# A change to a kernel

A Trainium2 kernel in raw Bass. Each change is traced through the code before it is run; then its result is given, and at the end why.

## The inputs

From the reference program:

~~~python
D_MODEL = 2048
BATCH = 1
SEQ = 256
DEPTH = 1
PLE_DIM = 256
EPS = 1e-6
GM_CHUNK = 128
GM_GROUP_DIM = 128
GM_GROUPS = D_MODEL // 256
GM_WIDTH = GM_GROUPS * GM_GROUP_DIM
DN_HEAD_DIM = 128
DN_HEADS = D_MODEL // DN_HEAD_DIM
DN_WIDTH = DN_HEADS * DN_HEAD_DIM
DN_CONV = 4
DN_CHUNK = 64
D_FF = ((-(-(8 * D_MODEL) // 3) + 255) // 256) * 256
IN_SIZES = (2 * GM_WIDTH, 3 * DN_WIDTH, DN_WIDTH, DN_HEADS, DN_HEADS, 2 * D_MODEL)
IN_WIDTH = sum(IN_SIZES)
IN_SPLIT_POINTS = tuple(int(c) for c in np.cumsum(IN_SIZES)[:-1])
kernel_name = "hybrid_gmlp_gated_deltanet_block"
~~~

The reference program's inputs, by name, type and shape:

~~~text
x: float32 [1, 256, 2048]
p: float32 [1, 1, 256, 256]
norm_mix: float32 [1, 2048]
w_in: float32 [1, 2048, 14368]
gm_v_norm: float32 [1, 1024]
gm_w_s: float32 [1, 8, 128, 128]
gm_b_s: float32 [1, 8, 128]
dn_conv_w: float32 [1, 4, 6144]
dn_a_log: float32 [1, 16]
dn_dt_bias: float32 [1, 16]
dn_out_norm: float32 [1, 128]
w_branch_a: float32 [1, 1024, 2048]
w_branch_b: float32 [1, 2048, 2048]
w_out: float32 [1, 2048, 2048]
norm_ffn: float32 [1, 2048]
w_gate_up: float32 [1, 2048, 11264]
w_down: float32 [1, 5632, 2048]
ple_norm: float32 [1, 2048]
w_ple_gate: float32 [1, 2048, 2048]
w_ple_proj: float32 [1, 256, 2048]
norm_final: float32 [2048]
~~~

## The kernel

This version passes the check below. Parts that the changes do not touch are left out, as marked.

~~~python
import numpy as np
import concourse.bass as bass
from concourse import mybir
F32 = mybir.dt.float32
F32R = mybir.dt.float32r
ACT = mybir.ActivationFunctionType
ALU = mybir.AluOpType
ds = bass.ds
P = 128
SEQ = 256
D = 2048
TILES = SEQ // P
# ... lines 13 to 21 left out
COLS = 256
WIDE = 512
HALF_K = 4
# ... lines 25 to 34 left out
NB = D // COLS
FB = FF // COLS
# ... lines 37 to 59 left out
def build(nc, win, wba, wa, wb, wo, wgu, wd, wpg, wpp, xT_d, pT_d, cols_d, hv_d, gmw_d, gmb_d, out_d):
# ... lines 61 to 63 left out
    def at(name, shape, dt, offset=None):
        size = int(np.prod(shape[1:])) * 4
        if offset is None:
# ... lines 67 to 71 left out
    raw = at("raw", [P, RING, HALF_K, COLS], F32)
    whi = at("whi", [P, RING, HALF_K, COLS], F32R)
    wlo = at("wlo", [P, RING, HALF_K, COLS], F32R)
# ... lines 75 to 104 left out
    vg = shared("vg", [P, TILES, GM], F32, 16)
# ... lines 106 to 128 left out
    ones = at("ones", [P, P], F32)
    R = at("R", [P, SEQ], F32)
    Rt = at("Rt", [P, SEQ], F32)
    hv = at("hv", [48, 3], F32)
    tok = at("tok", [P, 5, TILES, HEADS], F32)
    selg = at("selg", [48, GROUP], F32)
    length = at("length", [P, 3, 8], F32)
    rcol = at("rcol", [P, TILES], F32)
    vsum = at("vsum", [P, 2, TILES], F32)
    vrms = at("vrms", [P, TILES], F32)
# ... lines 139 to 144 left out
    acc = [nc.alloc_psum_tensor(f"acc{n}", [P, 2, WIDE], F32) for n in range(2)]
    ps = [nc.alloc_psum_tensor(f"ps{n}", [P, 2, WIDE], F32) for n in range(2)]
    psf = [x[:].rearrange("p a n -> p (a n)") for x in ps]
# ... lines 148 to 151 left out
    psv = [heads(x, SEQ) for x in psf]
    psq = [heads(x, P) for x in psf]
# ... lines 154 to 161 left out
    ba_out, rcol_out, rcol_done = sem("ba_out"), sem("rcol_out"), sem("rcol_done")
# ... lines 163 to 167 left out
    qk_sq, sel_done, g_out = sem("qk_sq"), sem("sel_done"), sem("g_out")
# ... lines 169 to 193 left out
    def load_half(sp, src, row, h, n):
        if not (isinstance(h, int) and h < RING):
            sp.wait_ge(lo_done, h - RING + 1)
        sp.dma_start(raw[:, n % RING], src[ds(row, P), :].rearrange("p (k n) -> p k n", k=HALF_K)).then_inc(raw_in[n % RING], 16)
    def split_hi(act, phase, i, n):
        h, s = half_of(phase, i, n + LEAD), (n + LEAD) % RING
        if isinstance(h, int) and h >= TOTAL:
            return
        act.wait_ge(raw_in[s], i * (16 * PER[phase] // RING) + 16 * (H0[phase] // RING + (n + LEAD) // RING + 1))
        if not (isinstance(h, int) and h < RING):
            act.wait_ge(half_used, h - RING + 1)
        nc.scalar.activation(whi[:, s], raw[:, s], ACT.Copy).then_inc(hi_done, 1)
    def split_lo(dve, phase, i, n):
        h, s = half_of(phase, i, n + LEAD), (n + LEAD) % RING
        if isinstance(h, int) and h >= TOTAL:
# ... lines 209 to 217 left out
    def use_half(pe, phase, i, n, buf, first, last, h, x, rows=False):
        s = n % RING
        pe.wait_ge(lo_done, half_of(phase, i, n) + 1)
        for kt in range(WIDE_K if rows else HALF_K):
            if rows:
                k = WIDE_K * h + kt
                begin, end = first and kt == 0, last and kt == WIDE_K - 1
                for m in range(TILES):
# ... lines 226 to 229 left out
                    mm = nc.tensor.matmul(o, xl, whi_w[:, s, kt], start=False, stop=end, skip_group_check=True)
            else:
                begin, end = first and kt == 0, last and kt == HALF_K - 1
                for m in range(2):
                    mm = products(acc[buf][:, m], s, kt, m, x, HALF_K * h + kt, begin, end)
        mm.then_inc(half_used, 1)
    def acc_free(pe, phase, i, buf, n):
        u = use_of(phase, i, buf, n)
        if not (isinstance(u, int) and u == 0):
# ... lines 239 to 251 left out
    with nc.Block() as block:
# ... lines 253 to 308 left out
        def _(pool):
# ... lines 310 to 313 left out
            g.memset(ones[:], 1.0).then_inc(consts_made, 1)
# ... lines 315 to 369 left out
            g.affine_select(out=gmw[:], in_=gmw[:], compare_op=ALU.is_ge, fill=0.0, base=0,
                            pattern=[[0, GMT], [1, P]], channel_multiplier=-1).then_inc(gm_masked, 1)
            def residual(n):
                s = res[n]
                pool.wait_ge(sq_summed, n + 1)
                g.memset(sqsum[:], 0.0).then_inc(s["added"], 1)
                pool.wait_ge(s["added"], 1)
                with pool.Fori(0, 2) as i:
                    for q in range(4):
                        pool.wait_ge(s["sq"], 4 * i + q + 1)
                        g.tensor_tensor(sqsum[:], sqsum[:], piece(t[1], q % 2), ALU.add).then_inc(s["added"], 1)
                        pool.wait_ge(s["added"], 4 * i + q + 2)
            residual(0)
            with pool.Fori(0, FB // 2) as i:
                for j in range(2):
                    pool.wait_ge(ff_silu, 2 * i + j + 1)
                    g.tensor_tensor(piece(t[1], j), piece(t[0], j), over(R[:], 2), ALU.mult).then_inc(ff_gate, 1)
            residual(1)
            pool.wait_ge(sq_summed, 3)
            chain(g.memset(sqsum[:], 0.0), v0 + 1)
            def final_gain(q):
                pool.wait_ge(ple_sq, q + 1)
                if q < NB - 1:
                    g.tensor_tensor(sqsum[:], sqsum[:], piece(t[1], q % 2), ALU.add).then_inc(sq_added, 1)
                g.tensor_tensor(tiles(xT, q), tiles(xT, q), bc(cols[:, C_FIN + 2 * q:C_FIN + 2 * q + 2], SEQ), ALU.mult).then_inc(ple_gain, 1)
                if q < NB - 1:
                    pool.wait_ge(sq_added, 9 + q)
            for q in range(NB):
                if q < NB - 1:
                    pool.wait_ge(ple_sig, q + 1)
                    if q == 0:
                        pool.wait_ge(pw_done, NB)
                    g.tensor_tensor(piece(t[0], q % 2), piece(t[0], q % 2), tiles(pw, q), ALU.mult).then_inc(ple_prod, 1)
                if q > 0:
                    final_gain(q - 1)
            final_gain(NB - 1)
            pool.wait_ge(r_done, 4)
            pool.wait_ge(ple_gain, 8)
            for c in range(6, 8):
                g.tensor_tensor(xT[:, 2 * c:2 * c + 2], xT[:, 2 * c:2 * c + 2], over(R[:], 2), ALU.mult).then_inc(out_pool, 1)
        @block.tensor
        def _(pe):
            mm = nc.tensor.matmul
            def gemm(phase, i, n0, halves, buf, use, x, rows=False, after=None):
                acc_free(pe, phase, i, buf, use)
                for n in range(halves):
                    use_half(pe, phase, i, n0 + n, buf, n == 0, n == halves - 1, n, x, rows)
                    if after and n in after:
                        after[n]()
            def sum_squares(n):
                for k in range(2):
                    last = mm(psf[0][:, 0:SEQ], ones[:], sqsum[:, k], start=(k == 0), stop=(k == 1))
                last.then_inc(sq_summed, 1)
            def beta_a():
                pe.wait_ge(wba_scaled, 1)
                for k in range(KD):
                    last = mm(psf[1][0:48, 0:SEQ], wba_sb[:, k], xT[:, k], start=(k == 0), stop=(k == KD - 1))
                last.then_inc(ba_out, 1)
                pe.wait_ge(r_done, 1)
                for m in range(TILES):
                    last = mm(psf[0][:, COLS + m:COLS + m + 1], R[0:1, m * P:(m + 1) * P], ones[0:1, 0:1], start=True, stop=True)
                last.then_inc(rcol_out, 1)
            def tok_columns():
                pe.wait_ge(ba_act, 5)
                pe.wait_ge(ba_dve, 7)
                pe.wait_ge(rcol_done, 1)
                for m in range(TILES):
                    last = nc.tensor.transpose(psf[1][:, m * 80:m * 80 + 80], bg[:, m * P:(m + 1) * P], ident[0:80, 0:80])
                last.then_inc(tok_T, 1)
            def first_sum():
                pe.wait_ge(sq_added, 8)
                sum_squares(0)
            pe.wait_ge(consts_made, 6)
            def x_part(c):
                return lambda: pe.wait_ge(x0_lo, c + 1)
            x_part(0)()
            def tok_tile(ap, h, m):
                return ap[:, h, m * P:(m + 1) * P]
            def columns(src, n, signal):
                for h in range(GROUP):
                    for m in range(TILES):
                        c = 8 * n + 2 * h + m
                        last = mm(psf[0][:, c:c + 1], tok_tile(src, h, m), ones[:, 0:1], start=True, stop=True)
                last.then_inc(signal, 1)
            def rows(src, signal):
                for b in range(2):
                    last = mm(ps[0][:, b], ones[:], piece(src, b).rearrange("p h n -> p (h n)"), start=True, stop=True)
                last.then_inc(signal, 1)
            def k_columns(g):
                pe.wait_ge(qk_sq, 2 * g + 1)
                columns(t[1], 1, qk_len)
            def k_rows(g):
                pe.wait_ge(k_diag_done, g + 1)
                rows(t[1], k_rows_out)
            def q_columns(g):
                pe.wait_ge(qk_sq, 2 * g + 2)
                pe.wait_ge(ps_free, g + 1)
                columns(t[0], 0, qk_len)
            def g_rows(g):
                if isinstance(g, int):
                    pe.wait_ge(ps_free, 1)
                else:
                    pe.wait_ge(qkT_done, g)
                pe.wait_ge(sel_done, g + 1)
                for h in range(GROUP):
                    last = mm(psv[1][:, h], selg[32:48, h:h + 1].to_broadcast([16, P]), bg[32:48, :], start=True, stop=True)
                last.then_inc(g_out, 1)
            def gram_m(g):
                if isinstance(g, int):
                    pe.wait_ge(g_copied, 1)
                else:
                    pe.wait_ge(o_gained, g)
                    pe.wait_ge(delta_act, 3 * g)
                pe.wait_ge(k_normed, g + 1)
                for m in range(TILES):
                    for h in range(GROUP):
                        last = mm(psq[1][:, 4 * m + h], tok_tile(kn, h, m), tok_tile(kn, h, m), start=True, stop=True)
                last.then_inc(gram_m_out, 1)
            def transpose_k(g):
                pe.wait_ge(negm_done, g + 1)
                for m in range(TILES):
# ... lines 491 to 493 left out
            def gram_q(g):
                pe.wait_ge(conv_silu, 2 * g + 2)
                pe.wait_ge(k_scaled, 2 * g + 2)
                for m in range(TILES):
                    for h in range(GROUP):
                        last = mm(psq[1][:, 4 * m + h], tok_tile(kn, h, m), tok_tile(conv[0], h, m), start=True, stop=True)
                last.then_inc(gram_q_out, 1)
            def q_gram_columns(g):
                gram_q(g)
                q_columns(g)
            def last_rows(d):
                return NGROUPS if isinstance(d, int) else d + 2
            def transpose_v(d):
# ... lines 507 to 509 left out
                for m in range(TILES):
# ... lines 511 to 514 left out
            def merge32_a(d):
# ... lines 516 to 518 left out
                for a, (top, low) in enumerate(PAIRS):
                    for x in range(8):
                        last = mm(ps[0][top:top + 32, a, 32 * x:32 * x + 32], negm[low:low + 32, x, top:top + 32],
                                  diagT[low:low + 32, x], start=True, stop=True)
                last.then_inc(merge_out, 1)
            def merge32_b(d):
                pe.wait_ge(merge_act, 5 * d + 2)
                pe.wait_ge(diag_turned, d + 1)
                pe.wait_ge(v_scaled, 2 * d + 2)
                carry_wait(pe)
                for a, (top, low) in enumerate(PAIRS):
                    for x in range(8):
                        last = mm(ps[1][top:top + 32, a, 32 * x:32 * x + 32], diag[top:top + 32, x],
                                  p32[top:top + 32, x], start=True, stop=True)
                for x in range(8):
                    last = mm(ps[1][32:64, 0, 256 + 32 * x:288 + 32 * x], p32[0:32, x], diag[0:32, x], start=True, stop=True)
                last.then_inc(merge_out, 1)
            def merge64_a(d):
                pe.wait_ge(invT_placed, 4 * d + 4)
                pe.wait_ge(merge_dve, 4 * d + 2)
                pe.wait_ge(merge_act, 5 * d + 5)
                carry_wait(pe)
                for x in range(8):
                    last = mm(ps[0][0:64, 0, 64 * x:64 * x + 64], negm[64:128, x, 0:64], invT[64:128, x, 64:128], start=True, stop=True)
                last.then_inc(merge_out, 1)
            def merge64_b(d):
                pe.wait_ge(merge_dve, 4 * d + 3)
                carry_wait(pe)
                for x in range(8):
                    last = mm(ps[0][0:64, 1, 64 * x:64 * x + 64], inv[0:64, x, 0:64], p64[:, x], start=True, stop=True)
                last.then_inc(merge_out, 1)
            def first_tile(d):
                pe.wait_ge(merge_dve, 4 * d + 4)
                for h in range(GROUP):
                    last = mm(psq[1][:, h], invT[:, h], vbeta[:, h], start=True, stop=True)
                last.then_inc(delta_out, 1)
                for h in range(GROUP):
                    last = mm(psq[1][:, 4 + h], kbeg[:, h], invT[:, 4 + h], start=True, stop=True)
                last.then_inc(delta_out, 1)
            def carry(d):
                pe.wait_ge(delta_act, 3 * d + 1)
                for h in range(GROUP):
                    last = mm(psq[0][:, h], ktail[:, h], vnew[:, h], start=True, stop=True)
                last.then_inc(delta_out, 1)
            def second_tile(d):
                pe.wait_ge(delta_dve, 2 * d + 2)
                for h in range(GROUP):
                    mm(psq[0][:, 4 + h], invT[:, 4 + h], vbeta[:, 4 + h], start=True, stop=False)
                    last = mm(psq[0][:, 4 + h], nwT[:, h], state[:, h], start=False, stop=True)
                last.then_inc(delta_out, 1)
            def outputs(d):
                pe.wait_ge(delta_act, 3 * d + 2)
                pe.wait_ge(qdec_done, d + 1)
                for h in range(GROUP):
                    mm(psv[1][:, h, 0:P], vnew[:, h], qkT[:, h], start=True, stop=True)
                    mm(psv[1][:, h, P:SEQ], vnew[:, 4 + h], qkT[:, 4 + h], start=True, stop=False)
                    last = mm(psv[1][:, h, P:SEQ], state[:, h], qdec[:, h], start=False, stop=True)
                last.then_inc(delta_out, 1)
            def o_columns(d, g=None):
                pe.wait_ge(delta_act, 3 * d + 3)
                if g is not None:
                    pe.wait_ge(k_normed, g + 1)
                columns(t[2], 2, o_len)
            def o_row(d):
                pe.wait_ge(o_diag, d + 1)
# ... lines 584 to 591 stand in the diff
                    if n0 <= n < n0 + width:
                        steps.setdefault(n - n0, []).append(lambda: f(*a))
                if d is not None:
                    for n, f in FINISH.items():
                        put(n, f, d)
# ... lines 597 to 604 stand in the diff
            def group(g, d, extra={}):
                for p in range(6):
                    after = {n: (lambda fs: lambda: [f() for f in fs])(fs) for n, fs in stages(d, g, p * HID, HID).items()}
                    for n, f in extra.items():
                        if p * HID <= n < (p + 1) * HID:
# ... lines 610 to 616 stand in the diff
                pe.wait_ge(v_normed, TILES)
                pe.wait_ge(gm_masked, 1)
                pe.wait_ge(ps_free, NGROUPS + 1)
                for x in range(GMT):
                    for m in range(TILES):
                        last = mm(psv[x // 4][:, x % 4, m * P:(m + 1) * P], vg[:, m, x * P:(x + 1) * P], gmw[:, x], start=True, stop=True)
                last.then_inc(sv_out, 1)
            for p in range(2):
                last_steps = {n: (lambda fs: lambda: [f() for f in fs])(fs) for n, fs in stages(NGROUPS - 1, None, p * HWIDE, HWIDE).items()}
                gemm("uv", 0, p * HWIDE, HWIDE, p, 0, ax, rows=True, after=last_steps)
            for p in range(4):
                gemm("uv", 0, 2 * HWIDE + p * HID, HID, p % 2, 1 + p // 2, ax, after={0: spatial} if p == 3 else None)
            with pe.Fori(0, 2) as i:
                for b in range(4):
                    gemm("z", i, b * HID, HID, b % 2, b // 2, ax)
            with pe.Fori(0, NB // 2) as i:
                for b in range(2):
                    gemm("mix", i, MIX * b, HID, 0, 2 * b, ax)
                    gemm("mix", i, MIX * b + HID, HID, 1, 2 * b, ax)
                    pe.wait_ge(ya_lo, 2)
                    gemm("mix", i, MIX * b + 2 * HID, HGM, 0, 2 * b + 1, ya)
                    pe.wait_ge(yb_lo, NB)
                    gemm("mix", i, MIX * b + 2 * HID + HGM, HID, 1, 2 * b + 1, yb)
            def operand_ready(done, last):
                return lambda: pe.wait_ge(done, last)
            pe.wait_ge(mix_lo, 6)
            for b in range(4):
                gemm("out", 0, b * HID, HID, b % 2, b // 2, mx, after={2: operand_ready(mix_lo, 8)} if b == 0 else None)
            with pe.Fori(1, 2) as i:
                for b in range(4):
                    gemm("out", i, b * HID, HID, b % 2, b // 2, mx)
            def next_sum(n):
                def f():
                    pe.wait_ge(res[n]["added"], 9)
                    if n == 1:
                        pe.wait_ge(pw_done, NB)
                    sum_squares(n + 1)
                return f
            pe.wait_ge(res[0]["lo"], 6)
            first = {0: {2: operand_ready(res[0]["lo"], 8)}, 1: {0: next_sum(0)}}
            for b in range(4):
                gemm("ffn", 0, b * HID, HID, b % 2, b // 2, ax, after=first.get(b))
            with pe.Fori(1, FB // 2) as i:
                for b in range(4):
                    gemm("ffn", i, b * HID, HID, b % 2, b // 2, ax)
            pe.wait_ge(ff_lo, FB - 2)
            for b in range(4):
                gemm("down", 0, b * HFF, HFF, b % 2, b // 2, fx, after={HFF - 2: operand_ready(ff_lo, FB)} if b == 0 else None)
            with pe.Fori(1, 2) as i:
                for b in range(4):
                    gemm("down", i, b * HFF, HFF, b % 2, b // 2, fx)
            pe.wait_ge(p_lo, 1)
            for n in range(PER["proj"]):
                pe.wait_ge(lo_done, half_of("proj", 0, n) + 1)
                for c in range(2):
                    if n % 2 == 0:
                        acc_free(pe, "proj", 0, c, n // 2)
# ... lines 674 to 692 left out
            for k in range(2):
                mm(psf[0][:, 0:SEQ], ones[:], sqsum[:, k], start=(k == 0), stop=False)
            pe.wait_ge(ple_sq, NB)
            for k in range(2):
                last = mm(psf[0][:, 0:SEQ], ones[:], t[1][:, 2 + k], start=False, stop=(k == 1))
            last.then_inc(sq_summed, 1)
        @block.scalar
        def _(act):
# ... lines 701 to 704 left out
            def root(n):
                act.wait_ge(mean_inv, 2 * n + 2)
                f(R[:], Rt[:], ACT.Sqrt).then_inc(r_done, 1)
# ... lines 708 to 710 left out
            def pre_part(p, g):
                if not (isinstance(g, int) and g == 0 and p < 2):
# ... lines 713 to 735 left out
            def silu_k(g):
                silu_qk(1, 0, g)
            def silu_q(g):
                silu_qk(0, 1, g)
            def k_root(d):
                act.wait_ge(k_inv, d + 1)
                f(length[:, 1], length[:, 1], ACT.Sqrt).then_inc(k_rooted, 1)
            def g_exp(d):
                act.wait_ge(g_copied, d + 1)
                f(vnew[:, 4:8], gb[:, :, P:SEQ], ACT.Exp).then_inc(exp_done, 1)
            def g_copy(d):
                act.wait_ge(g_out, d + 1)
                f(gb[:], psv[1], ACT.Copy).then_inc(g_copied, 1)
            def decay_m(d):
                act.wait_ge(diff_done, 2 * d + 1)
                f(negm[:], negm[:], ACT.Exp, scale=-1.0).then_inc(decay_done, 1)
            def decay_q(d):
                act.wait_ge(diff_done, 2 * d + 2)
                f(qkT[:], qkT[:], ACT.Exp).then_inc(decay_done, 1)
            def silu_v(d):
                act.wait_ge(conv_done, 12 * d + 12)
                f(conv[2][:], conv[2][:], ACT.Silu).then_inc(convv_silu, 1)
            def copy_p32(d):
                act.wait_ge(merge_out, 4 * d + 1)
                for a, top in enumerate((0, 64)):
                    f(p32[top:top + 32], heads(ps[0][top:top + 32, a, 0:256], 32), ACT.Copy).then_inc(merge_act, 1)
                act.wait_ge(diag_turned, d + 1)
                for a in range(2):
                    part = slice(32 * a, 32 * a + 32)
                    f(inv[part, :, part], diag[part], ACT.Copy).then_inc(merge_act, 1)
            def copy_inv(d):
                act.wait_ge(merge_out, 4 * d + 2)
                f(inv[32:64, :, 0:32], heads(ps[1][32:64, 0, 256:512], 32), ACT.Copy).then_inc(merge_act, 1)
            def copy_v0(d):
                act.wait_ge(delta_out, 5 * d + 1)
                f(vnew[:, 0:4], psq[1][:, 0:4], ACT.Copy).then_inc(delta_act, 1)
            def copy_v1(d):
                act.wait_ge(delta_out, 5 * d + 4)
                f(vnew[:, 4:8], psq[0][:, 4:8], ACT.Copy).then_inc(delta_act, 1)
            def square_o(d):
                act.wait_ge(delta_out, 5 * d + 5)
                f(t[2][:], psv[1], ACT.Square).then_inc(delta_act, 1)
            def o_rt(d):
                act.wait_ge(o_mean, 2 * d + 2)
                f(length[:, 2], length[:, 2], ACT.Sqrt).then_inc(o_root, 1)
            def store_m(g):
                act.wait_ge(negm_done, g + 1)
                carry_wait(act)
                for a in range(4):
                    act.dma_start(scratch_m[:, a].rearrange("x i j -> i x j"),
                                  negm[32 * a:32 * a + 32, :, 32 * a:32 * a + 32]).then_inc(m_stored, 16)
            def load_m(g):
                act.wait_ge(m_stored, 64 * (g + 1))
                carry_wait(act)
                for q in range(4):
                    act.dma_start(blk_m[32 * q:32 * q + 32].rearrange("p i j -> p (i j)"),
                                  scratch_m.rearrange("x a i j -> (x a) (i j)")).then_inc(m_in, 16)
            def store_x(d):
                act.wait_ge(x_inv, d + 1)
                carry_wait(act)
                for q in range(4):
                    act.dma_start(scratch_x[:, :, :, q].rearrange("x a c i -> (x a) c i"),
                                  blk_xT[32 * q:32 * q + 32]).then_inc(x_stored, 16)
            def load_diag(d):
                act.wait_ge(x_stored, 64 * (d + 1))
                carry_wait(act)
# ... lines 802 to 809 stand in the diff
                f(hv[32:48, 2:3], hv[32:48, 1:2], ACT.Exp).then_inc(ba_act, 1)
                act.wait_ge(ba_dve, 3)
                f(g2[32:48, :], g2[32:48, :], ACT.Exp, scale=-1.0).then_inc(ba_act, 1)
                act.wait_ge(ba_act, 3)
                f(g2[32:48, :], g2[32:48, :], ACT.Ln, bias=1.0).then_inc(ba_act, 1)
            def tails():
                act.wait_ge(ba_dve, 7)
                f(bg[64:80, 0:P], bg[32:48, 0:P], ACT.Exp, bias=bg[32:48, P - 1:P], scale=-1.0).then_inc(ba_act, 1)
            def tok_exp():
                act.wait_ge(tok_done, 2)
                f(tok[:, 3], tok[:, 1], ACT.Exp).then_inc(tok_eg, 1)
            for n in range(GH):
                if n % HID == 0 and n > 0:
                    pre_part(n // HID - 1, 0)
                split_hi(act, "qkv", 0, n)
                if n < 3:
                    x_square(2 * n + 2)
# ... lines 827 to 835 stand in the diff
                for stage in FIRST.get(n, ()):
                    stage(0)
            with act.Fori(1, NGROUPS) as g:
                for n in range(GH):
                    if n % HID == 0:
                        pre_part((n // HID - 1) % 6, g if n else g - 1)
                    split_hi(act, "qkv", g, n)
                    for stage in FINISH.get(n, ()):
                        stage(g - 1)
                    for stage in START.get(n, ()):
                        stage(g)
            def v_block(b):
                acc_full(act, "uv", 0, HWIDE * (b + 1))
                if b == 0:
                    act.wait_ge(qdec_done, NGROUPS)
                    act.wait_ge(gram_q_out, NGROUPS)
                for m in range(TILES):
                    x = f(vg[:, m, WIDE * b:WIDE * (b + 1)], acc[b][:, m], ACT.Gelu, scale=rcol[:, m:m + 1])
                    x.then_inc(v_gelu, 1)
                    if m == TILES - 1:
                        act.wait_ge(v_gelu, 4 * b + 3)
                        act.sem_inc(acc_read[b], 1)
                    else:
                        act.wait_ge(v_gelu, 4 * b + 2 * m + 1)
                    f(t[2][:, 0:2].rearrange("p a n -> p (a n)"), vg[:, m, WIDE * b:WIDE * (b + 1)], ACT.Square,
                      accum_out=vsum[:, b, m:m + 1]).then_inc(v_gelu, 1)
                    act.wait_ge(v_gelu, 4 * b + 2 * m + 2)
            def u_block(b):
                act.wait_ge(u_scaled, b + 1)
                f(tiles(uT, b), piece(t[0], b % 2), ACT.Gelu).then_inc(u_gelu, 1)
            def u_part(b):
                act.wait_ge(ps_free, NGROUPS + 1)
                low_part("uv", 0, 2 * HWIDE + (b + 1) * HID, b % 2, piece(t[0], b % 2))
            for n in range(PER["uv"]):
                if n == 0:
                    pre_part(5, NGROUPS - 1)
                if n in (20, 24, 28):
                    u_part(n // 4 - 5)
                split_hi(act, "uv", 0, n)
                for stage in FINISH.get(n, ()):
                    stage(NGROUPS - 1)
                if n in (7, 15):
                    v_block(n // 8)
                if n == 18:
                    act.wait_ge(v_mean, 3)
                    f(vrms[:], vrms[:], ACT.Sqrt).then_inc(v_root, 1)
                if n in (20, 24, 28):
                    u_block(n // 4 - 5)
            u_part(3)
            u_block(3)
            for j in range(2):
                act.wait_ge(ya_dve, j + 1)
                f(yahi[:, 4 * j:4 * j + 4], ytmp[:, 4 * j:4 * j + 4], ACT.Copy).then_inc(ya_hi, 1)
            act.wait_ge(p_in, 16)
            f(phi[:], praw[:], ACT.Copy).then_inc(p_hi, 1)
            with act.Fori(0, 2) as i:
                for b in range(4):
# ... lines 893 to 980 left out
        def _(dve):
# ... lines 982 to 985 left out
            def mean(n):
                dve.wait_ge(sq_summed, n + 1)
                v.tensor_scalar(Rt[:], psf[0][:, 0:SEQ], 1.0 / D, EPS, ALU.mult, ALU.add).then_inc(mean_inv, 1)
# ... lines 989 to 1009 left out
            def scale_pre(p, g):
                x = piece(pre, p % 2)[:, :, 4:]
                v.tensor_tensor(x, x, over(R[:], 2), ALU.mult).then_inc(pre_done, 1)
# ... lines 1013 to 1026 left out
            def conv_a(c, p):
                return lambda g: convolve(c, p, g, 0)
            def conv_b(c, p):
                return lambda g: convolve(c, p, g, 1)
            def k_mean(g):
                dve.wait_ge(qk_len, 2 * g + 1)
                x = length[:, 1]
                v.tensor_scalar(x, psf[0][:, 8:16], EPS, None, ALU.add).then_inc(qk_mean, 1)
                dve.wait_ge(qk_mean, 2 * g + 1)
                v.reciprocal(x, x).then_inc(k_inv, 1)
            def q_mean(g):
                dve.wait_ge(qk_len, 2 * g + 2)
                v.tensor_scalar(length[:, 0], psf[0][:, 0:8], EPS, P * EPS, ALU.add, ALU.mult).then_inc(qk_mean, 1)
# ... lines 1040 to 1042 left out
            def k_diag(g):
                dve.wait_ge(k_rooted, g + 1)
                diagonal(1, k_diag_done)
            def norm_k(g):
                dve.wait_ge(k_rows_out, g + 1)
                v.tensor_tensor(kn[:], psv[0], conv[1][:], ALU.mult).then_inc(k_normed, 1)
            def decay_q(g):
# ... lines 1050 to 1056 left out
            def diff_m(d):
                dve.wait_ge(g_copied, d + 1)
                for m in range(TILES):
# ... lines 1060 to 1063 left out
            def diff_q(d):
                for m in range(TILES):
                    for h in range(GROUP):
                        x = v.scalar_tensor_tensor(qkT[:, 4 * m + h], gb[:, h, m * P:(m + 1) * P], token(1, m, h, d), mask_q[:],
                                                   ALU.subtract, ALU.min)
                x.then_inc(diff_done, 1)
            def make_negm(d):
                dve.wait_ge(gram_m_out, d + 1)
                dve.wait_ge(decay_done, 2 * d + 1)
                for m in range(TILES):
                    for h in range(GROUP):
                        x = v.scalar_tensor_tensor(negm[:, 4 * m + h], psq[1][:, 4 * m + h], token(4, m, h, d), negm[:, 4 * m + h],
                                                   ALU.mult, ALU.mult)
                x.then_inc(negm_done, 1)
            def scale_v(d):
                dve.wait_ge(vT_out, d + 1)
                for m in range(TILES):
                    v.tensor_tensor(vbeta[:, 4 * m:4 * m + 4], psq[1][:, 4 * m:4 * m + 4], tokens(0, m, d), ALU.mult).then_inc(v_scaled, 1)
            def scale_k(d):
                dve.wait_ge(kT_out, d + 1)
                v.tensor_tensor(ktail[:], psq[1][:, 0:4], tokens(2, 0, d), ALU.mult).then_inc(k_scaled, 1)
                v.tensor_tensor(kbeg[:], psq[1][:, 4:8], tokens(3, 1, d), ALU.mult).then_inc(k_scaled, 1)
            def make_qkT(d):
                dve.wait_ge(gram_q_out, d + 1)
                dve.wait_ge(decay_done, 2 * d + 2)
                v.tensor_tensor(qkT[:], psq[1], qkT[:], ALU.mult).then_inc(qkT_done, 1)
            def turn_diag(d):
                dve.wait_ge(diagT_in, 16 * (d + 1))
                v.transpose(diag[:].rearrange("p x i -> p (x i)"), diagT[:].rearrange("p x i -> p (x i)")).then_inc(diag_turned, 1)
            def copy_invT32(d):
                dve.wait_ge(merge_out, 4 * d + 2)
                for a, (top, low) in enumerate(((0, 32), (64, 96))):
                    v.tensor_copy(invT[top:top + 32, :, low:low + 32], heads(ps[1][top:top + 32, a, 0:256], 32)).then_inc(merge_dve, 1)
            def copy_p64(d):
                dve.wait_ge(merge_out, 4 * d + 3)
                v.tensor_copy(p64[:], heads(ps[0][0:64, 0], 64)).then_inc(merge_dve, 1)
            def copy_invT64(d):
                dve.wait_ge(merge_out, 4 * d + 4)
                v.tensor_copy(invT[0:64, :, 64:128], heads(ps[0][0:64, 1], 64)).then_inc(merge_dve, 1)
            def copy_nwT(d):
                dve.wait_ge(delta_out, 5 * d + 2)
                v.tensor_scalar(nwT[:], psq[1][:, 4:8], -1.0, None, ALU.mult).then_inc(delta_dve, 1)
            def copy_state(d):
                dve.wait_ge(delta_out, 5 * d + 3)
                v.tensor_copy(state[:], psq[0][:, 0:4]).then_inc(delta_dve, 1)
            def o_inv(d):
                dve.wait_ge(o_len, d + 1)
                v.scalar_tensor_tensor(length[:, 2], psf[0][:, 16:24], 1.0 / P, length[:, 0], ALU.mult, ALU.add).then_inc(o_mean, 1)
                dve.wait_ge(o_mean, 2 * d + 1)
                v.reciprocal(length[:, 2], length[:, 2]).then_inc(o_mean, 1)
            def o_gain(d):
                dve.wait_ge(delta_act, 3 * d + 3)
                v.tensor_scalar(oT[:, ds(GROUP * d, GROUP)], psv[1], cols[:, C_DNO:C_DNO + 1], None, ALU.mult).then_inc(o_gained, 1)
            def o_diagonal(d):
                dve.wait_ge(o_root, d + 1)
                diagonal(2, o_diag)
            def norm_o(d):
                dve.wait_ge(o_gained, d + 1)
                dve.wait_ge(o_rows, d + 1)
                o = oT[:, ds(GROUP * d, GROUP)]
# ... lines 1124 to 1136 stand in the diff
                        stage(g)
# ... lines 1138 to 1145 stand in the diff
                dve.wait_ge(ba_dve, 1)
                v.tensor_scalar(g1[32:48, :], g1[32:48, :], hv[32:48, 0:1], None, ALU.add).then_inc(ba_dve, 1)
                dve.wait_ge(ba_dve, 2)
                v.scalar_tensor_tensor(g2[32:48, :], g1[32:48, :], -1.0, g1[32:48, :], ALU.mult, ALU.max).then_inc(ba_dve, 1)
                dve.wait_ge(rcol_out, 1)
                v.tensor_copy(rcol[:], psf[0][:, COLS:COLS + TILES]).then_inc(rcol_done, 1)
            def sum_g():
                dve.wait_ge(ba_act, 4)
                v.scalar_tensor_tensor(g1[32:48, :], g1[32:48, :], 0.0, g2[32:48, :], ALU.max, ALU.add).then_inc(ba_dve, 1)
                dve.wait_ge(ba_dve, 4)
                v.tensor_scalar(g2[32:48, :], g1[32:48, :], hv[32:48, 2:3], -1.0, ALU.mult, ALU.mult).then_inc(ba_dve, 1)
                dve.wait_ge(ba_dve, 5)
                for m in range(TILES):
                    v.tensor_tensor_scan(bg[32:48, m * P:(m + 1) * P], ones[32:48, :], g2[32:48, m * P:(m + 1) * P], 0.0,
                                         ALU.mult, ALU.add).then_inc(ba_dve, 1)
            def tok_copy():
                dve.wait_ge(tok_T, 1)
                src = psf[1][:, 0:160].rearrange("p (m c) -> p m c", m=TILES)
                for k in (1, 0, 2):
                    v.tensor_copy(tok[:, k], src[:, :, 32 * k:32 * k + 16]).then_inc(tok_done, 1)
                dve.wait_ge(tok_done, 3)
                v.tensor_scalar(tok[:, 4], tok[:, 0], -1.0, None, ALU.mult).then_inc(tok_done, 1)
                dve.wait_ge(tok_eg, 1)
                v.tensor_tensor(tok[:, 3], tok[:, 3], tok[:, 0], ALU.mult).then_inc(tok_done, 1)
                dve.wait_ge(tok_done, 5)
                dve.sem_inc(ps_free, 1)
            for n in range(GH):
                split_lo(dve, "qkv", 0, n)
                if n == 6:
                    mean(0)
# ... lines 1176 to 1183 stand in the diff
                steps(n, None, 0)
                if n % HID == HID - 1:
                    evac(n // HID, 0)
                    if n >= HID:
                        scale_pre(n // HID, 0)
            with dve.Fori(1, NGROUPS) as g:
                for n in range(GH):
                    split_lo(dve, "qkv", g, n)
                    steps(n, g - 1, g)
                    if n % HID == HID - 1:
                        evac(n // HID, g)
                        scale_pre(n // HID, g)
            def v_norm():
                dve.wait_ge(v_gelu, 8)
                v.tensor_tensor(vrms[:], vsum[:, 0], vsum[:, 1], ALU.add).then_inc(v_mean, 1)
                dve.wait_ge(v_mean, 1)
                v.tensor_scalar(vrms[:], vrms[:], 1.0 / GM, EPS, ALU.mult, ALU.add).then_inc(v_mean, 1)
                dve.wait_ge(v_mean, 2)
                v.reciprocal(vrms[:], vrms[:]).then_inc(v_mean, 1)
            def v_scale():
                dve.wait_ge(v_root, 1)
                for m in range(TILES):
                    v.tensor_scalar(vg[:, m], vg[:, m], vrms[:, m:m + 1], None, ALU.mult).then_inc(v_normed, 1)
            def u_block(b):
                times_row("uv", b, b % 2, piece(t[0], b % 2), u_scaled)
            def sv_bias():
                dve.wait_ge(sv_out, 1)
                for x in range(GMT):
                    ins = v.scalar_tensor_tensor(ytmp[:, x].rearrange("p (m t) -> p m t", m=TILES),
                                                 psv[x // 4][:, x % 4].rearrange("p (m t) -> p m t", m=TILES), cols[:, C_GMV + x:C_GMV + x + 1],
                                                 over(gmb[:, x], TILES), ALU.mult, ALU.add)
                ins.then_inc(sv_biased, 1)
            def times_row(phase, n, buf, dst, scaled):
                sum_parts(phase, n, buf, dst)
                v.tensor_tensor(dst, dst, over(R[:], 2), ALU.mult).then_inc(scaled, 1)
            for n in range(PER["uv"]):
                split_lo(dve, "uv", 0, n)
                steps(n, NGROUPS - 1, None)
                if n == 16:
                    v_norm()
                if n == 19:
                    v_scale()
                if n in (19, 23, 27):
                    u_block(n // 4 - 4)
                if n == 29:
                    sv_bias()
            u_block(3)
            dve.wait_ge(sv_biased, 1)
            for j in range(2):
                dve.wait_ge(u_gelu, 2 * j + 2)
                v.tensor_tensor(ytmp[:, 4 * j:4 * j + 4], ytmp[:, 4 * j:4 * j + 4], uT[:, 4 * j:4 * j + 4], ALU.mult).then_inc(ya_dve, 1)
            for j in range(2):
                dve.wait_ge(ya_hi, j + 1)
                v.tensor_tensor(yalo[:, 4 * j:4 * j + 4], ytmp[:, 4 * j:4 * j + 4], yahi[:, 4 * j:4 * j + 4].bitcast(F32), ALU.subtract).then_inc(ya_lo, 1)
            dve.wait_ge(p_hi, 1)
            v.tensor_tensor(plo[:], praw[:], phi[:].bitcast(F32), ALU.subtract).then_inc(p_lo, 1)
            def take_lo(hi, lo, src, blk, done, signal):
# ... lines 1241 to 1283 left out
            def ffn(i, first=False):
                for b in range(2):
# ... lines 1286 to 1292 left out
                    v.tensor_tensor(gate, gate, over(R[:], 2), ALU.mult).then_inc(ff_scaled, 1)
# ... lines 1294 to 1316 left out
            def ple_scale(q):
                x = piece(t[0], q % 2)
                v.tensor_tensor(x, x, over(R[:], 2), ALU.mult).then_inc(ple_scaled, 1)
# ... lines 1320 to 1345 left out
            for c in range(6):
                v.tensor_tensor(xT[:, 2 * c:2 * c + 2], xT[:, 2 * c:2 * c + 2], over(R[:], 2), ALU.mult).then_inc(out_dve, 1)
def halves(w):
    k, n = w.shape
    x = w.reshape(k // (HALF_K * P), HALF_K, P, n // COLS, COLS).transpose(3, 0, 2, 1, 4)
    return np.ascontiguousarray(x.reshape(-1, HALF_K * COLS))
def wide_halves(w):
    k, n = w.shape
    x = w.reshape(k // (WIDE_K * P), WIDE_K, P, n // WIDE, WIDE).transpose(3, 0, 2, 1, 4)
    return np.ascontiguousarray(x.reshape(-1, HALF_K * COLS))
def pair_halves(w):
    n = w.shape[1]
    x = w.reshape(PLE // P, P, n // (2 * COLS), 2, COLS).transpose(2, 1, 3, 0, 4)
    return np.ascontiguousarray(x.reshape(-1, HALF_K * COLS))
# ... lines 1360 to 1396 left out
~~~

## The check

Each version is built for the chip and then run in the instruction-level simulator with its race detector on. The run must end, and the outputs must be finite and agree with the reference within bounds. A version can fail by a data race, a semaphore race, a deadlock, NaN or inf, wrong values, a read of memory that it has not written, or a refusal by the build. The simulator fills memory that was never written with NaN and refuses most reads of bytes that still belong to an earlier tile.

## Change 1, to the kernel above

~~~diff
--- before.py
+++ after.py
@@ -584,8 +584,8 @@
                 rows(t[2], o_rows)
             FINISH = {3: transpose_v, 5: merge32_a, 6: merge32_b, 7: merge64_a, 8: merge64_b, 9: first_tile, 10: carry,
                       11: second_tile, 12: outputs}
-            FIRST = {15: g_rows, 16: gram_m, 18: transpose_k, 22: q_gram_columns}
-            START = {1: g_rows, 14: gram_m, 18: transpose_k, 22: q_gram_columns}
+            FIRST = {12: k_columns, 13: k_rows, 15: g_rows, 16: gram_m, 18: transpose_k, 22: q_gram_columns}
+            START = {1: g_rows, 11: k_columns, 12: k_rows, 14: gram_m, 17: transpose_k, 21: q_gram_columns}
             def stages(d, g, n0, width):
                 steps = {}
                 def put(n, f, *a):
@@ -597,8 +597,6 @@
                     put(13, o_columns, d, g)
                     put(14, o_row, d)
                 if g is not None:
-                    put(11, k_columns, g)
-                    put(12, k_rows, g)
                     for n, f in (FIRST if isinstance(g, int) else START).items():
                         put(n, f, g)
                 return steps
@@ -610,7 +608,7 @@
                             n -= p * HID
                             after[n] = (lambda a, b: lambda: (a(), b()))(after[n], f) if n in after else f
                     gemm("qkv", g, p * HID, HID, p % 2, p // 2, ax, after=after)
-            group(0, None, extra={0: x_part(1), 1: x_part(2), 2: x_part(3), 5: first_sum, 6: beta_a, 12: tok_columns})
+            group(0, None, extra={0: x_part(1), 1: x_part(2), 2: x_part(3), 5: first_sum, 6: beta_a, 13: tok_columns})
             with pe.Fori(1, NGROUPS) as g:
                 group(g, g - 1)
             def spatial():
@@ -802,8 +800,8 @@
                 act.dma_start(diagT[:], scratch_x.rearrange("x a c q i -> (a c q) x i")).then_inc(diagT_in, 16)
             FINISH = {2: (silu_v,), 3: (store_x,), 4: (load_diag,), 6: (copy_p32,), 7: (copy_inv,), 10: (copy_v0,), 12: (copy_v1,),
                       13: (square_o,), 14: (o_rt,)}
-            FIRST = {10: (silu_k,), 12: (k_root,), 15: (g_copy,), 16: (decay_m,), 17: (store_m, g_exp, decay_q), 18: (load_m,), 21: (silu_q,)}
-            START = {2: (g_copy,), 10: (silu_k,), 11: (decay_m,), 12: (k_root,), 15: (store_m,), 16: (load_m, g_exp, decay_q), 21: (silu_q,)}
+            FIRST = {11: (silu_k,), 13: (k_root,), 15: (g_copy,), 16: (decay_m,), 17: (store_m, g_exp, decay_q), 18: (load_m,), 20: (silu_q,)}
+            START = {2: (g_copy,), 10: (silu_k,), 11: (decay_m,), 12: (k_root,), 15: (store_m,), 16: (load_m,), 18: (silu_q,), 19: (g_exp, decay_q)}
             def beta_g():
                 act.wait_ge(ba_dve, 1)
                 f(bg[0:16, :], g1[0:16, :], ACT.Sigmoid).then_inc(ba_act, 1)
@@ -827,9 +825,9 @@
                     x_square(2 * n + 3)
                 if n == 6:
                     root(0)
-                if n == 8:
+                if n == 11:
                     beta_g()
-                if n == 11:
+                if n == 13:
                     tails()
                 if n == 14:
                     tok_exp()
@@ -1124,13 +1122,14 @@
                 v.tensor_tensor(o, o, psv[0], ALU.mult).then_inc(ps_free, 1)
             def select_heads(g):
                 v.tensor_copy(selg[32:48, :], ident[32:48, ds(32 + GROUP * g, GROUP)]).then_inc(sel_done, 1)
-            FINISH = {0: (make_qkT, conv_a(2, 2)), 1: (conv_b(2, 2),), 4: (scale_v,), 5: (turn_diag,), 7: (copy_invT32,), 8: (copy_p64,),
+            FINISH = {0: (make_qkT, conv_b(2, 2)), 4: (scale_v,), 5: (turn_diag,), 7: (copy_invT32,), 8: (copy_p64,),
                       9: (copy_invT64,), 10: (copy_nwT,), 11: (copy_state,), 13: (o_gain,), 14: (o_inv, o_diagonal), 15: (norm_o,)}
-            FIRST = {11: (select_heads,), 12: (k_mean, k_diag), 13: (norm_k,), 16: (diff_m, make_negm), 17: (diff_q,),
-                     18: (conv_a(0, 1),), 19: (conv_b(0, 1),), 20: (scale_k,), 21: (decay_q,), 23: (q_mean,)}
-            START = {0: (select_heads,), 10: (diff_m,), 12: (k_mean, k_diag), 13: (norm_k,), 15: (make_negm,), 16: (diff_q,),
-                     18: (conv_a(0, 1),), 19: (conv_b(0, 1),), 20: (scale_k,), 21: (decay_q,), 23: (q_mean,)}
-            CONV_K = {8: conv_a(1, 0), 9: conv_b(1, 0)}
+            FIRST = {11: (select_heads,), 13: (k_mean, k_diag), 14: (norm_k,), 16: (diff_m, make_negm), 17: (diff_q,),
+                     20: (scale_k,), 21: (decay_q,), 23: (q_mean,)}
+            START = {0: (select_heads,), 10: (diff_m,), 12: (k_mean, k_diag), 13: (norm_k,), 15: (make_negm,), 17: (diff_q,),
+                     18: (scale_k,), 20: (decay_q,), 22: (q_mean,)}
+            FIRST_CONV = {8: conv_a(1, 0), 9: conv_b(1, 0), 14: conv_a(0, 1), 18: conv_b(0, 1), 22: conv_a(2, 2)}
+            CONV = {5: conv_a(1, 0), 8: conv_b(1, 0), 13: conv_a(0, 1), 16: conv_b(0, 1), 21: conv_a(2, 2)}
             def steps(n, d, g):
                 if g is not None:
                     for stage in (FIRST if isinstance(g, int) else START).get(n, ()):
@@ -1138,8 +1137,9 @@
                 if d is not None:
                     for stage in FINISH.get(n, ()):
                         stage(d)
-                if g is not None and n in CONV_K:
-                    CONV_K[n](g)
+                conv_at = FIRST_CONV if isinstance(g, int) else CONV
+                if g is not None and n in conv_at:
+                    conv_at[n](g)
             def beta_a():
                 dve.wait_ge(ba_out, 1)
                 v.tensor_tensor(g1[:], psf[1][0:48, 0:SEQ], R[0:48, :], ALU.mult).then_inc(ba_dve, 1)
@@ -1176,8 +1176,9 @@
                 if n == 7:
                     dve.wait_ge(r_done, 1)
                     scale_pre(0, 0)
+                if n == 10:
                     beta_a()
-                if n == 9:
+                if n == 12:
                     sum_g()
                 if n == 14:
                     tok_copy()
~~~

### Trace

1. The diff, hunk by hunk.
- PE tables: group 0 runs `k_columns` at 12 and `k_rows` at 13. Later groups keep 11 and 12, with `transpose_k` 18→17 and `q_gram_columns` 22→21. Banks of ps[0] and ps[1].
- `put(11, k_columns)` and `put(12, k_rows)` go, replaced by the tables.
- `tok_columns` 12→13 (psf[1]).
- ACT: group 0 `silu_k` 10→11, `k_root` 12→13, `silu_q` 21→20. Later groups `silu_q` 21→18, `g_exp` and `decay_q` 16→19.
- ACT: `beta_g` 8→11, `tails` 11→13.
- DVE tables: `conv_b(2, 2)` to FINISH 0; V's first half moves into its own group (22 or 21). Later groups run K at 5/8 and Q at 13/16; group 0 runs Q at 14/18. `diff_q`, `scale_k`, `decay_q`, `q_mean` shift. Group 0 `k_mean`/`k_diag` go to 13, `norm_k` to 14.
- `steps` picks FIRST_CONV or CONV.
- DVE `beta_a` 7→10, `sum_g` 9→12.

2. Sizes. D = 2048 in halves of 4·128 rows gives HID = 4 and GH = 24. Parts 0,1 feed K, parts 2,3 feed Q, parts 4,5 feed V, closing at n = 3, 7, 11, 15, 19, 23. `piece(pre, p % 2)` alternates two pieces.

3. Can group 0 deadlock around `beta_a`? PE's `beta_a` at 6 needs r_done 1 (ACT 6). DVE runs `conv_a(1, 0)` at 8, `conv_b(1, 0)` at 9, then `beta_a` at 10, whose ba_out and rcol_out are met by PE 6. It raises ba_dve to 3. ACT 11 waits for ba_dve 1 and 3 and brings ba_act to 4. DVE 12 `sum_g` waits for ba_act 4 and takes ba_dve to 7. ACT 13 `tails` waits for 7 and makes ba_act 5. DVE 11 `evac(2, 0)` pairs with ACT's `pre_part(2, 0)`, which opens step 12, after `silu_k`; `silu_k` needs convolutions from DVE 8 and 9. The chain runs forward.

4. Group 0, K path. PE 12 `k_columns` needs qk_sq 1 from ACT 11. DVE 13 `k_mean` needs qk_len 1 and raises k_inv. ACT 13 runs `tails`, then `k_root`. DVE 13 `k_diag` follows, and PE 13 `k_rows` waits for k_diag_done 1. `group` calls the stage before the extra, so `k_rows` precedes `tok_columns`, which wants ba_act 5, ba_dve 7, rcol_done 1: all reached by ACT 13 and DVE 12. DVE 14 `tok_copy` exchanges with ACT 14 `tok_exp`, and then `norm_k` runs.

5. `norm_k` now comes after `tok_copy`'s `dve.sem_inc(ps_free, 1)`. Could a waiter on ps_free 1 overwrite psv[0] before `norm_k` reads it? `g_rows(0)` at 15 writes psv[1]. `q_columns(0)` at 22 writes psf[0], but PE already passed `pe.wait_ge(k_normed, g + 1)` in `gram_m` at 16.

6. Is `k_columns(0)` still ordered after DVE's read of the rcol columns? `beta_a` ends with `v.tensor_copy(rcol[:], psf[0][:, COLS:COLS + TILES])`, columns 256:258. `k_columns` writes 8:16, same bank. Formerly the copy at 7 preceded the convolutions at 8 and 9 that feed `silu_k`, so qk_sq carried the order. Now the convolutions precede the copy, and `beta_g`'s ba_dve 3 fires one instruction before it.
- Bytes do not overlap. The first overlapping write is `k_rows`, held by k_diag_done from DVE 13, after the copy in DVE's strict FIFO.
- The other edge is `use_half(12)`'s lo_done 13. DVE splits half 12 at step 12 − LEAD; LEAD is not printed, so LEAD = 1 orders the copy and a larger LEAD does not.
- The Trainium skill calls a same-bank access by two engines at once a collision, even at disjoint columns. To coincide, the two-column copy would have to outlast ACT's Exp, Ln, Silu and square that follow ba_dve 3. rcol_out is raised by PE back at 6, before `use_half(7)`, so the copy is unlikely to be held up there. This is a gap in explicit ordering with a wide time margin, and it stays as the main risk.

7. psf[1] in group 0: DVE's `beta_a` reads [0:48, 0:256] at 10; the next writer, `tok_columns`, waits for ba_dve 7, past that read.

8. Convolution data. In group 1, K's first half at 5 follows `scale_pre(0)` at 3; its second at 8 follows part 1 at 7. Q: 13 after 11, and 16 after 15. V: 21 after 19, then the next 0 after 23. Group 0: 14 after 11, 18 after 15, 22 after 19. This fits if the last argument of `convolve` picks the piece. Its body and the waits of `pre_part` are left out, so neither that nor its scratch can be confirmed. The sequence K a, K b, Q a, Q b, V a, V b is unchanged, so conv_done counts keep their meaning, for example `12 * d + 12` in `silu_v`.

9. Early rewriting of conv buffers. conv[2] at DVE 21: the old V was read by `transpose_v` at PE 3, and DVE's `scale_v` at 4 waited for vT_out. conv[0] at 13: `gram_q(g-1)` was awaited by `make_qkT` at DVE 0, and the old `decay_q`'s qdec_done by `outputs` at PE 12, before `k_rows`, whose k_rows_out `norm_k` awaits at DVE 13 ahead of the convolution. conv[1] at 5: the old `norm_k`'s k_normed was awaited by PE's `gram_m`, whose gram_m_out `make_negm` awaited on DVE.

10. Group 1 tail. PE 14 `gram_m`, DVE 15 `make_negm`, PE 17 `transpose_k` (negm_done 2), DVE 18 `scale_k`, PE 21 `gram_q` (k_scaled 4, conv_silu 4 from ACT 18), then `q_columns` with ps_free 2, reached by `norm_o(0)` at DVE 15. DVE 22 `q_mean` finds qk_len 4. Each consumer sits at or behind its producer's step; the same holds for g = 3.

11. `g_exp` at ACT 19 writes vnew[:, 4:8]. The previous reader, `outputs(d)` at PE 12, is covered by `square_o` at ACT 13 waiting for delta_out 5d+5. `decay_q` at ACT 19 needs diff_done 2g+2 from DVE 17. DVE's `decay_q` at 20 has its waits left out. In the old order `silu_q` followed `g_exp` on ACT by five steps, so exp_done alone could not have covered both; now `silu_q` comes first on the same queue. gb is next rewritten by `g_copy` after `g_rows`, which waits for qkT_done.

12. Step n = 0. In groups 1 to 3 and in "uv", FINISH 0 runs `make_qkT` and then `conv_b(2, 2)`; `silu_v` at ACT 2 gets 12d+12. At PE 11 and 12 FINISH entries are put before START, so `second_tile`/`k_columns` and `outputs`/`k_rows` keep their order.

13. Weighing. No cycle appears, and counts and buffer reuse hold on the printed lines. The riskiest new access is `k_columns(0)` in the bank of the rcol copy. Its bytes are disjoint, and the overlapping write is closed by `pe.wait_ge(k_diag_done, g + 1)`. If anything trips, a race over that bank is likeliest. The forecast is a pass, with moderate confidence.

Verdict before the run: it passes the check (chance of passing: 62 in 100).

### Result

The version failed with a data race.

~~~text
PsumBankConflict: PSUM bank conflict (core 0): PE WRITE(ps0) and the earlier DVE READ(ps0) both use PSUM bank 4, partitions 0-31, and nothing orders them: the earlier instruction is DVE instruction #56 and engine PE is only synchronized with DVE instructions through #55.
Prior Instruction I-10856 : DVE TensorCopy wait:S[rcol_out]>=1 out=[dt.float32@rcol_106_set:[[2, 128], [1, 2]]] in=[dt.float32@ps0_set+256:[[1024, 128], [1, 2]]]  update:S[rcol_done]++1
Current Instruction I-3011 :  PE Matmult wait:S[qk_sq]>=1 out=[dt.float32@ps0_set+8:[[1024, 128], [1, 1]]] in=[dt.float32@ones_99_set:[[128, 128], [1, 1]], dt.float32@t1_111_set:[[1024, 128], [1, 128]]] start_tensor_calc=True stop_tensor_calc=True tile_size=(128, 128) tile_position=(0, 0) 
~~~

## Trying a fix

Step 6 found this: DVE #56 is the `rcol` copy from `ps0_set+256`, PE's matmul at `ps0_set+8` is `k_columns(0)`, and the edges held by PE end at #55. The repair makes the first `k_columns` wait for `rcol_done` 1, the copy's own increment.

~~~diff
--- before.py
+++ after.py
@@ -457,4 +457,6 @@
                 last.then_inc(signal, 1)
             def k_columns(g):
+                if isinstance(g, int):
+                    pe.wait_ge(rcol_done, 1)
                 pe.wait_ge(qk_sq, 2 * g + 1)
                 columns(t[1], 1, qk_len)
~~~

The wait orders the first column matmul after the copy of DVE step 10. That copy needs only `rcol_out`, raised at PE step 6, so no cycle through PE step 12 appears on the printed lines. Later groups are untouched, and no count changes. The remaining risk is a fault that this early stop hid, likely in the left-out waits of `convolve`, `pre_part` or DVE's `decay_q`. A pass is likelier than not. Chance of passing: 77 in 100.

The patched version passed the check.

The pass confirms that `rcol_done` 1 before the first `k_columns` closes the conflict, and no second fault showed; the patched version was not run on a chip. The patch cures the fault. The forecast's "needs only `rcol_out`" is false: `beta_a` first waits for ba_out and for ba_dve 1 and 2. Its hidden risk in left-out waits was a guess. Moving the rcol columns out of that bank is another possible mend.

## Why change 1 failed

The rule is in the Trainium skill's PSUM page: two engines that access one bank and quadrant at the same time collide even at disjoint columns. The message reports such a pair with no order between them. Before change 1 the copy ran at DVE step 7, ahead of the K convolutions that feed `silu_k`, so qk_sq carried the order. The bodies of `convolve` and `silu_qk` are left out, so that chain is inferred from the stage tables. By that page a chip raises an error if the two overlap in time, and the read can return wrong data; whether they would overlap was not run.

The trace in hindsight. Step 6 found the very pair and even the right edge: "`beta_g`'s ba_dve 3 fires one instruction before it". It then let go on a time argument, that the copy "would have to outlast ACT's Exp, Ln, Silu and square". A time margin is not an order, and the message faults the two accesses because "nothing orders them".

Step 13 then named `k_columns(0)` as the riskiest access but rested on disjoint bytes and on `pe.wait_ge(k_diag_done, g + 1)`, which does close the overlapping write. That wait stands in `k_rows`, which is issued after `k_columns`, so it leaves `k_columns` itself unprotected. The patched version puts the missing wait inside `k_columns`.

The remaining hope in step 6, lo_done 13 from `use_half(12)`, would order the copy only by accident of the prefetch depth, and the message shows that it did not. Step 6's phrase that bytes do not overlap is true and gives no protection within one bank and quadrant of PSUM.

To carry over. When a change moves a PSUM access on its engine, list the accesses by other engines to the same bank and quadrant, reads included. For each pair, require a wait at or before the later access on its own engine that can be met only after the earlier access has completed, directly or through a chain of waits. Disjoint columns or a wide time margin do not replace it.
